# A change to a kernel

A Trainium2 kernel in Tile. Each change is traced through the code before it is run; then its result is given, and at the end why.

## The inputs

From the reference program:

~~~python
D_MODEL = 1024
BATCH = 1
SEQ = 256
DEPTH = 1
GRID_W = 64
CTX_LEN = 256
EPS = 1e-6
S5_WIDTH = D_MODEL // 2
S5_GROUP = 16
S5_GROUPS = S5_WIDTH // S5_GROUP
S5_STATE = 64
GDN_HEADS = 4
GDN_DK = 128
GDN_DV = 128
GDN_QK = GDN_HEADS * GDN_DK
GDN_V = GDN_HEADS * GDN_DV
GDN_CONV_CH = 2 * GDN_QK + GDN_V
CONV_K = 5
CHUNK = 64
N_EXPERTS = 32
TOP_K = 4
D_EXPERT = D_MODEL
SWIGLU_LIMIT = 7.0
SWIGLU_ALPHA = 1.702
N_BRANCH = 2
IN_SPLITS = (S5_WIDTH, GDN_CONV_CH, GDN_V, 2 * GDN_HEADS, 2 * GDN_HEADS, N_BRANCH * D_MODEL)
IN_COLS = sum(IN_SPLITS)
kernel_name = "hybrid_s5_gdn_moe_prefix_dit_block"
_first_inputs = setup_inputs
_narrow_inputs = setup_inputs
~~~

The reference program's inputs, by name, type and shape:

~~~text
x: float32 [1, 256, 1024]
c: float32 [1, 1024]
ctx: float32 [1, 256, 1024]
c_ctx: float32 [1024]
w_mod: float32 [1, 1024, 6144]
b_mod: float32 [1, 6144]
norm1: float32 [1, 1024]
w_in: float32 [1, 1024, 4624]
s5_lam_re: float32 [1, 2, 32, 64]
s5_lam_im: float32 [1, 2, 32, 64]
s5_log_step: float32 [1, 2, 32]
s5_b_re: float32 [1, 2, 32, 64, 16]
s5_b_im: float32 [1, 2, 32, 64, 16]
s5_c_re: float32 [1, 2, 32, 16, 64]
s5_c_im: float32 [1, 2, 32, 16, 64]
s5_d: float32 [1, 512]
s5_w_glu: float32 [1, 512, 512]
s5_b_glu: float32 [1, 512]
gdn_conv: float32 [1, 5, 1536]
gdn_a_log: float32 [1, 2, 4]
gdn_dt_bias: float32 [1, 2, 4]
gdn_norm: float32 [1, 128]
w_branch_a: float32 [1, 512, 1024]
w_branch_b: float32 [1, 512, 1024]
w_out: float32 [1, 1024, 1024]
norm2: float32 [1, 1024]
w_router: float32 [1, 1024, 32]
b_router: float32 [1, 32]
w_gate_up: float32 [1, 32, 1024, 2048]
b_gate_up: float32 [1, 32, 2048]
w_down: float32 [1, 32, 1024, 1024]
b_down: float32 [1, 32, 1024]
norm_f: float32 [1024]
~~~

## The kernel

This version passes the check below. Parts that the changes do not touch are left out, as marked.

~~~python
import math
from contextlib import ExitStack, contextmanager
import concourse.bass as bass
import concourse.tile as tile
from concourse import mybir
F32 = mybir.dt.float32
F32R = mybir.dt.float32r
I32 = mybir.dt.int32
U32 = mybir.dt.uint32
AF = mybir.ActivationFunctionType
OP = mybir.AluOpType
PSUM = bass.MemoryType.PSUM
DRAM = bass.MemoryType.DRAM
# ... lines 14 to 18 left out
def dram(ap, off, dims):
    return bass.AP(tensor=ap.tensor, offset=ap.offset + off, ap=dims)
class Kern:
    def __init__(self, tc, I, out):
        self.tc, self.nc, self.I, self.out = tc, tc.nc, I, out
    def build(self):
        with ExitStack() as es:
            tc = self.tc
            self.con = es.enter_context(tc.tile_pool(name="con", bufs=1))
            self.dr = es.enter_context(tc.tile_pool(name="dr", bufs=1, space=DRAM))
            self.ps = es.enter_context(tc.tile_pool(name="ps", bufs=2, space=PSUM))
# ... lines 30 to 34 left out
    TAGS = dict(s1=(1024, 2), s5=(512, 4), p5=(512, 3), g1=(1024, 2), g5=(512, 3), c2=(256, 4), rw=(544, 2), cs=(4, 3),
                sg=(256, 1), sd=(128, 1), kq=(1024, 1))
    REGS = ("H0", "H1", "R0", "R1", "R2", "R3", "U", "XC", "XL", "V", "Q", "PA", "PB", "GA", "K")
    def w(self, shape, name, tag=None, dt=F32):
        if tag is None:
            return self.con.tile(list(shape), dt, name=name)
        size, bufs = self.TAGS[tag]
        n = 1
        for x in shape[1:]:
            n *= x
        assert n <= size, (name, n)
        return self.wk.tile(list(shape), dt, name=name, tag=tag, bufs=bufs)
    def r(self, reg, name, dt=F32):
        assert reg in self.REGS
        return self.wk.tile([128, 2048], dt, name=name, tag="r" + reg, bufs=1)
# ... lines 50 to 52 left out
    def pt(self, tag, name="ps"):
        return self.ps.tile([128, 512], F32, name=name, tag=tag, bufs=2)
    rank = None
    def mm(self, out, lhsT, rhs, start, stop, **kw):
        with self.ranked():
            self.nc.tensor.matmul(out, lhsT, rhs, start=start, stop=stop, **kw)
    def tr(self, out, in_, ident):
        with self.ranked():
            self.nc.tensor.transpose(out, in_, ident)
# ... lines 62 to 68 left out
    def tt(self, out, a, b, op, eng=None):
        (eng or self.nc.vector).tensor_tensor(out, a, b, op=op)
    def act(self, out, in_, func, **kw):
        self.nc.scalar.activation(out, in_, func, **kw)
    def consts(self):
        nc, con, I = self.nc, self.con, self.I
        self.ident = con.tile([128, 128], F32, name="ident")
        nc.gpsimd.memset(self.ident, 0.0)
        nc.gpsimd.affine_select(self.ident, self.ident, pattern=[[-1, 128]], compare_op=OP.not_equal,
                                fill=1.0, base=0, channel_multiplier=1)
        self.ones = con.tile([128, 128], F32, name="ones")
        nc.gpsimd.memset(self.ones, 1.0)
        self.le = con.tile([128, 64], F32, name="le")
        self.st = con.tile([128, 64], F32, name="st")
        for d in range(2):
            s = slice(64 * d, 64 * d + 64)
            sg = 1 if d == 0 else -1
            nc.gpsimd.affine_select(self.le[s], self.ones[s, :64], pattern=[[sg, 64]], compare_op=OP.is_ge,
                                    fill=0.0, base=0, channel_multiplier=-sg)
            nc.gpsimd.affine_select(self.st[s], self.ones[s, :64], pattern=[[-sg, 64]], compare_op=OP.is_gt,
                                    fill=0.0, base=0, channel_multiplier=sg)
# ... lines 90 to 99 stand in the diff
    def smalls(self):
        nc = self.nc
        self.col = {}
        for n, k in self.VECS:
            self.col[n] = self.w([128, k], "col_" + n)
            (nc.sync if n in ("c", "c_ctx") else nc.scalar).dma_start(self.col[n], dram(self.I[n], 0, [[k, 128], [1, k]]))
        self.gnh = self.w([128, 1], "gnh")
        nc.vector.tensor_scalar(self.gnh, self.col["gdn_norm"], 0.5, None, op0=OP.mult)
    def front(self):
        tc, nc = self.tc, self.nc
# ... lines 110 to 116 left out
        for _ in range(self.WIN0):
# ... lines 118 to 126 left out
        step = dict(
            k=self.proj_k(), u=self.proj_u(), v=self.proj_v(), q=self.proj_q(), gate=self.gate(),
            mod=self.mod2(), br=self.br(), ba=self.branch_a())
        for x in self.ORDER.split():
            n, _, times = x.partition("*")
            n, _, pr = n.partition("@")
            for _ in range(int(times or 1)):
# ... lines 134 to 138 left out
                    next(step[n])()
                else:
                    getattr(self, n)()
                if pr:
                    tc.cur_priority = p0
        self.rank = None
        assert not any([list(x) for x in step.values()])
        self.gdn_scan()
        tc.cur_priority += 5000
# ... lines 148 to 154 stand in the diff
        self.sc = self.con.tile([128, 8, 34], F32, name="sc")
        nc.gpsimd.memset(self.sc, 0.0)
        self.act(self.sc[:, :, 1], self.col["c"], AF.Silu)
        self.act(self.sc[:, :, 2], self.col["c_ctx"], AF.Silu)
        w = I["w_mod"]
        def run(cb, nb, tag, regs=()):
            ps = []
            def step(j, b):
                if not ps:
                    ps.append(self.pt("o"))
                if (j, b) == ((0, 0) if nb == 1 else (4, 1)):
                    bm = self.w([128, 512], "modrow", tag)
                    nc.gpsimd.memset(bm, 0.0)
                    for x in range(2):
                        nc.scalar.dma_start(bm[x::32], dram(I["b_mod"], cb + 2048 * (x if nb == 2 else 0), [[512, 4], [1, 512]]))
                    ps.append(bm)
                p, bm = ps[0], ps[-1]
                t = self.r(regs[j], "wm") if j < len(regs) else self.ld("wm")
                nc.sync.dma_start(t, dram(w, j * 128 * 6144 + cb + b * 2048, [[6144, 128], [1, 2048]]))
                last = j == 7 and b == nb - 1
                for q in range(4):
                    self.mm(p[32 * q:32 * q + 32], self.sc[:, j, 1 - b:33 - b], t[:, 512 * q:512 * q + 512],
                            start=(j == 0 and b == 0), stop=last, tile_position=(0, 32 * q))
                if last:
                    self.modrow = bm
                    self.tt(bm, bm, p, OP.add)
                    if nb == 2:
                        self.modd = self.dr.tile([2, 4, 512], F32, name="modd")
# ... lines 183 to 186 left out
        for f in run(0, 1, "p5", ("R0", "R1", "H0", "H1", "GA")):
            f()
    def mod1_end(self):
# ... lines 190 to 192 left out
        for b in range(4):
            self.tr(p[:, 128 * b:128 * b + 128], self.modrow[:, 128 * b:128 * b + 128], self.ident)
        v = p.rearrange("p (b q r) -> p q b r", q=4, r=32)
        self.hsh = self.con.tile([128, 2, 8], F32, name="hsh")
        self.ha = self.con.tile([128, 2, 8], F32, name="ha")
# ... lines 198 to 205 left out
    def modvecs(self):
        nc = self.nc
        v = [[self.w([128, 512], nm, tag) for _ in range(2)]
             for nm, tag in (("gt1", "s5"), ("sh2", "s5"), ("a2", "p5"), ("n2", "g5"))]
        for h in range(2):
            for i in range(3):
                nc.scalar.dma_start(v[i][h], dram(self.modd, i * D + 512 * h, [[0, 128], [1, 512]]))
            nc.scalar.dma_start(v[3][h], dram(self.I["norm2"], 512 * h, [[0, 128], [1, 512]]))
            nc.vector.scalar_tensor_tensor(v[2][h], v[2][h], 1.0, v[3][h], op0=OP.add, op1=OP.mult)
        self.gt1, self.sh2, self.a2 = v[:3]
    def load_x(self):
        nc, I = self.nc, self.I
# ... lines 218 to 220 left out
        for a in range(2):
            nc.sync.dma_start(self.ct[:, a], dram(I["ctx"], 128 * D * a, [[D, 128], [1, D]]))
    def seat(self, c):
        return c if c < 4 else 4 + (c - 5) % 4
    def rows(self, eng, tile, ap, load):
        for t, a, b, off in ((0, 0, 128, 64), (1, 0, 64, 192), (1, 64, 128, 0)):
            x, v = dram(ap, off * D, [[D, b - a], [1, D]]), tile(t, a, b)
            eng.dma_start(v, x) if load else eng.dma_start(x, v)
    def load_h(self):
        nc, I = self.nc, self.I
# ... lines 231 to 238 left out
        xn = [self.r(n, "xn").rearrange("p (a d) -> p a d", a=2) for n in ("U", "XC")]
# ... lines 240 to 242 left out
        C, L = slice(0, 256), slice(256, 512)
        raw = [self.r("PA", "hraw0"), self.r("PB", "hraw1")]
        for j in range(8):
            p = self.pt("pg"[j % 2])
            for t in range(4):
                self.tr(p[:, 128 * t:128 * t + 128], xn[t // 2][:, t % 2, 128 * j:128 * j + 128],
                                    self.ident)
            self.act(part(raw, j), p, AF.Copy)
        def modulate():
            self.f = [self.r("H0", "h0"), self.r("H1", "h1")]
# ... lines 253 to 259 left out
    def lat(self):
# ... lines 261 to 273 left out
    def s5_load(self, part):
        nc, I = self.nc, self.I
        if part == 0:
            self.L = self.r("R2", "L")[:, :768].rearrange("p (a b) -> p a b", b=32)
            nc.sync.dma_start(self.L[:, 0], dram(I["s5_lam_re"], 0, [[32, 128], [1, 32]]))
            nc.sync.dma_start(self.L[:, 1], dram(I["s5_lam_im"], 0, [[32, 128], [1, 32]]))
            for a in range(2):
                nc.sync.dma_start(self.L[64 * a:64 * a + 64, 2], dram(I["s5_log_step"], 32 * a, [[0, 64], [1, 32]]))
            return
        self.raw = self.r("Q", "s5raw").rearrange("p (i x c) -> p i x c", i=4, c=16)
        for i, nm in enumerate(("s5_b_re", "s5_b_im", "s5_c_re", "s5_c_im")):
            nc.sync.dma_start(self.raw[:, i], dram(I[nm], 0, [[512, 128], [1, 512]]))
    def cmul(self, outr, outi, ar, ai, br, bi, tmp, eng=None):
        self.tt(outr, ar, br, OP.mult, eng)
        self.tt(tmp, ai, bi, OP.mult, eng)
        self.tt(outr, outr, tmp, OP.subtract, eng)
        self.tt(outi, ar, bi, OP.mult, eng)
        self.tt(tmp, ai, br, OP.mult, eng)
        self.tt(outi, outi, tmp, OP.add, eng)
    def s5_prep(self):
        nc, wk = self.nc, self.wk
        V = nc.vector
# ... lines 296 to 303 left out
        mag, ang, k, r, m, cs, sn, t0, t1, den = (new() for _ in range(10))
# ... lines 305 to 308 left out
        V.tensor_scalar(k, k, 12582912.0, None, op0=OP.add)
# ... lines 310 to 319 left out
        ar, ai, fr, fi = (new() for _ in range(4))
# ... lines 321 to 336 left out
        PW = self.r("R3", "PW")[:, :576].rearrange("p (c s g) -> p c s g", c=2, s=9)
# ... lines 338 to 342 left out
        for n in (1, 2, 4):
            x = slice(1, 1 + n)
            o = slice(1 + n, 1 + 2 * n)
            br = PW[:, 0, n:n + 1].to_broadcast([128, n, 32])
            bi = PW[:, 1, n:n + 1].to_broadcast([128, n, 32])
            self.cmul(PW[:, 0, o], PW[:, 1, o], PW[:, 0, x], PW[:, 1, x], br, bi, tmp[:, :n])
        self.A8 = self.con.tile([128, 3, 5, 32], F32, name="A8")
# ... lines 350 to 356 left out
        for c in range(2):
            pv = PW[:, c].rearrange("p s (d g) -> p d s g", d=2)
            V.tensor_copy(PD[:, c, 0], pv[:, 0])
            V.tensor_copy(PD[:, c, 1], pv[:, 1, ::-1])
        self.BB = self.w([128, 32, 2, 16], "BB", "s1")
        frb = fr[:, :, None].to_broadcast([128, 32, 16])
        fib = fi[:, :, None].to_broadcast([128, 32, 16])
        self.cmul(self.BB[:, :, 0], self.BB[:, :, 1], self.raw[:, 0], self.raw[:, 1], frb, fib,
                  self.w([128, 32, 16], "bbt", "s5"))
        self.PD = PD
    def s5_C(self):
        nc = self.nc
        CC = [self.w([128, 32, 16], "CC", "s5") for _ in range(3)]
        for t, i, x in zip(CC, (2, 2, 3), (1.0, -1.0, -1.0)):
            self.act(t, self.raw[:, i], AF.Copy, scale=x)
        self.CC, self.R = CC, {}
# ... lines 373 to 376 left out
    def eng(self, who, i):
        return self.nc.vector if who[i] == "V" else self.nc.gpsimd
    def s5_R(self, d, reg):
        CC = self.CC
        s0 = 0 if d == 0 else 1
        rr, ri = (self.r(x, f"R{d}") for x in reg)
        vr = rr.rearrange("p (g j c) -> p g j c", g=16, j=8)
        vi = ri.rearrange("p (g j c) -> p g j c", g=16, j=8)
        for hb in range(4):
            t4 = self.w([128, 4, 8, 16], "rtmp", "g5")
            eng = self.eng(self.ENG_R, 4 * d + hb)
            h = slice(4 * hb, 4 * hb + 4)
            gh = slice(16 * d + 4 * hb, 16 * d + 4 * hb + 4)
            self.tt(vr[:, h], self.bc(CC[0][:, gh]), self.pw(d, 0, s0, hb), OP.mult, eng)
            self.tt(t4, self.bc(CC[2][:, gh]), self.pw(d, 1, s0, hb), OP.mult, eng)
            self.tt(vr[:, h], vr[:, h], t4, OP.add, eng)
            self.tt(vi[:, h], self.bc(CC[2][:, gh]), self.pw(d, 0, s0, hb), OP.mult, eng)
            self.tt(t4, self.bc(CC[1][:, gh]), self.pw(d, 1, s0, hb), OP.mult, eng)
            self.tt(vi[:, h], vi[:, h], t4, OP.add, eng)
        self.R[d, 0] = rr.rearrange("p (g k) -> p g k", g=16)
# ... lines 397 to 437 stand in the diff
        v = self.PD[:, c, d, s0:s0 + 8, 4 * hb:4 * hb + 4].rearrange("p s g -> p g s")
        return v[:, :, :, None].to_broadcast([128, 4, 8, 16])
    def s5_P(self, d):
        nc = self.nc
        s0 = 1 if d == 0 else 0
        dst = [self.r(x, f"P{d}").rearrange("p (g n) -> p g n", g=16) for x in (("PA", "PB") if d == 0 else ("R2", "V"))]
        for hb in range(4):
            gh = slice(16 * d + 4 * hb, 16 * d + 4 * hb + 4)
            v = [self.w([128, 4, 8, 16], f"pt{i}", "s5") for i in range(3)]
            self.cmul(v[0], v[1], self.bc(self.BB[:, gh, 0]), self.bc(self.BB[:, gh, 1]),
                      self.pw(d, 0, s0, hb), self.pw(d, 1, s0, hb), v[2], self.eng(self.ENG_P, 4 * d + hb))
            for c in range(2):
                q = self.pt("s")
                for i in range(4):
                    self.tr(q[:, 128 * i:128 * i + 128], v[c][:, i].rearrange("p j c -> p (j c)"),
# ... lines 453 to 465 stand in the diff
    W_IN = dict(u=(0, 4), q=(2, 4), k=(4, 4), v=(6, 4), gate=(8, 4), br=(10, 16))
    LOOK = 1
    WIN0 = 2
    def win_order(self):
        left = {n: iter([c + x // 2 if x % 2 == 0 else None for x in range(b)]) for n, (c, b) in self.W_IN.items()}
        for x in self.ORDER.split():
            n, _, times = x.partition("*")
            n = n.partition("@")[0]
            for _ in range(int(times or 1)):
# ... lines 475 to 477 left out
    def win_load(self):
        c = next(self.wins, None)
        if c is not None:
            t = self.ld("win")
            self.nc.sync.dma_start(t, dram(self.I["w_in"], c * 128 * 2048, [[2048, 128], [1, 2048]]))
            self.winq.append((c, t.rearrange("p (x j c) -> p x j c", x=2, j=8)))
# ... lines 484 to 496 left out
    def proj_lat(self, n, b):
# ... lines 498 to 503 left out
        for js in (range(4), range(4, 8)):
            for j in js:
                self.mm(p, wh[j], self.hx2[j], start=(j == 0), stop=(j == 7), skip_group_check=True)
            for j in js:
                self.mm(p[:, :256], wl[j], self.hx2[j][:, :256], start=False, stop=(j == 7), skip_group_check=True)
        return p[:, :256], p[:, 256:]
    def proj_u(self):
        nc = self.nc
        us = self.dr.tile([4, 128, 8, 64], F32, name="us")
        ut = []
# ... lines 514 to 522 stand in the diff
            for j in range(8):
                jj = 7 - j
                nc.scalar.dma_start(self.U[16 * jj:16 * jj + 16], dram(us, j * 64, [[512, 16], [8192, 32], [1, 64]]))
        return (lambda b=b: step(b) for b in range(5))
    def ba_load(self):
        w = self.wba = self.w([128, 8, 32], "wba", "c2")
        self.nc.sync.dma_start(w.rearrange("p j c -> p (j c)"), dram(self.I["w_in"], 18 * 128 * 2048, [[256, 128], [1, 256]]))
    def proj_ba(self):
        w = self.wba
        p = self.pt("p")
        for i in range(2):
            for q in range(4):
                self.mm(p[32 * q:32 * q + 32], w[:, 2 * q + i], self.h[2 * q + i], start=(i == 0), stop=(i == 1),
                        tile_position=(0, 32 * q))
        self.baT = self.w([128, 512], "baT", "g5")
        self.act(self.baT, p, AF.Copy)
    def conv(self, nm, c0, dst, h):
        nc = self.nc
        rows = slice(4, 8) if nm == "q" else slice(0, 8)
        nr = rows.stop - rows.start
        rt = self.raws[h % 2]
        if nm == "q":
            a, b = (x.rearrange("p (r t) -> p r t", t=64) for x in self.proj_lat("q", h))
            self.act(rt[:, rows, 2:66], a, AF.Copy)
            self.tt(rt[:, rows, 2:66], rt[:, rows, 2:66], b, OP.add)
        else:
            pv = self.proj_cm(nm, h).rearrange("p (r t) -> p r t", t=64)
            self.act(rt[:, rows, 2:66], pv, AF.Copy)
            self.act(rt[:, 1:4, 0:2], pv[:, 0:3, 62:64], AF.Copy)
            self.act(rt[:, 0:3, 66:68], pv[:, 1:4, 0:2], AF.Copy)
        blk = (c0 - 512) // 128 + h
        acc = self.w([128, 8, 64], "cacc", "p5")
        for k in range(5):
            sc = self.col["gdn_conv"][:, k * 12 + blk:k * 12 + blk + 1]
            if k == 0:
                self.act(acc[:, rows], rt[:, rows, 0:64], AF.Copy, scale=sc)
# ... lines 559 to 565 left out
    def l2(self, nm, dst, n):
# ... lines 567 to 576 left out
        for h in range(4):
            p = self.pt("g")
            for t in range(nt):
                self.mm(p[:, 128 * t:128 * t + 128], rn[:, nt * h + t:nt * h + t + 1].to_broadcast([128, 128]), self.ident,
# ... lines 581 to 597 left out
    def l2q(self):
# ... lines 599 to 613 left out
    def gate(self):
        def step(h):
            x, y = self.proj_lat("gate", h)
            gx, th = (self.w([128, 256], n, "p5") for n in ("gx", "gth"))
            self.act(gx, x, AF.Copy)
# ... lines 619 to 622 left out
    def br(self):
        self.gs, self.gsr = [], []
        def step(b):
            if b % 8 == 0:
                g = self.r(("PA", "PB")[b // 8], "gs").rearrange("p (b t) -> p b t", b=8)
                self.gsr.append(g)
                self.gs += [g[:, i] for i in range(8)]
            x, y = self.proj_lat("br", b)
            self.act(self.gs[b], x, AF.Copy)
# ... lines 632 to 634 left out
    def branch_a(self):
        nc, I = self.nc, self.I
        wa = []
        def step(b):
            if b == 0:
                for _ in range(2):
                    t = self.ld("wa")
                    wa.extend([t[:, :D], t[:, D:]])
                for q in range(4):
                    gm = (q % 2) * 2 + q // 2
                    nc.sync.dma_start(wa[q], dram(I["w_branch_a"], gm * 16 * D, [[64 * D, 8], [D, 16], [1, D]]))
# ... lines 646 to 655 left out
    def s5_in(self, d, P):
# ... lines 657 to 660 left out
        for c in range(2):
            for hb in range(2):
                p = self.pt("s")
                for s in range(8):
                    g2 = 8 * hb + s
                    for par in range(2):
                        self.mm(p[64 * par:64 * par + 64, 64 * s:64 * s + 64],
                                P[c][:, g2, 64 * par:64 * par + 64], self.U[:, 2 * g2 + par],
                                start=True, stop=True)
                pv = p.rearrange("p (s k) -> p k s", s=8)
                g = slice(8 * hb, 8 * hb + 8)
                self.act(XC[:, :, d, c, g], pv[:, 0:32], AF.Copy)
                if d == 0:
                    self.act(XL[:, 1:32, d, c, g], pv[:, 32:63], AF.Copy)
                    self.act(XL[:, 0:1, d, c, g], pv[:, 63:64], AF.Copy)
                else:
                    self.act(XL[:, 0:31, d, c, g], pv[:, 33:64], AF.Copy)
                    self.act(XL[:, 31:32, d, c, g], pv[:, 32:33], AF.Copy)
    def s5_scan(self):
# ... lines 680 to 683 left out
        tmp = self.r("PA", "sct").rearrange("p (d i n c g) -> p d i n c g", d=2, i=2, c=2, g=16)
        tmp = [[tmp[:, d, i] for i in range(2)] for d in range(2)]
        for lv in range(5):
            n = 16 >> lv
            st = 1 << lv
            for d in range(2):
# ... lines 690 to 696 left out
                ar = A8[:, 0, lv, d][:, None, None, :].to_broadcast([128, n, 2, 16])
                self.tt(t1[:, :n], E, ar, OP.mult, ENG[d])
                for c in range(2):
                    ai = A8[:, 2 - c, lv, d][:, None, :].to_broadcast([128, n, 16])
# ... lines 701 to 705 left out
    def s5_steps(self):
# ... lines 707 to 717 left out
        ar = A8[:, 0, 0][:, :, None, :].to_broadcast([128, 2, 2, 16])
        ai = A8[:, 2:0:-1, 0].rearrange("p c d g -> p d c g")
        for s in range(1, 32):
            X0, X1 = at(s - 1, 32 - s), at(s, 31 - s)
            self.tt(u1, X0, ar, OP.mult, G)
            self.tt(u2, X0[:, :, ::-1], ai, OP.mult, G)
            self.tt(X1, X1, u1, OP.add, G)
            self.tt(X1, X1, u2, OP.add, G)
    def s5_out(self):
        nc, wk, I = self.nc, self.wk, self.I
        z = self.w([128, 8, 8, 16], "z", "s1")
# ... lines 729 to 740 stand in the diff
                    for c in range(2):
                        for cg in range(4):
                            par, g2 = cg // 2, 2 * slot + cg % 2
                            r = slice(64 * par, 64 * par + 64)
                            o = p[32 * cg:32 * cg + 32, 128 * sl:128 * sl + 128]
                            self.mm(o, self.XL[r, :, d, c, g2], self.R[d, c][r, g2],
                                    start=False, stop=(sl == 3 and d == 1 and c == 1), skip_group_check=True)
            pv = p.rearrange("p (s i c) -> p i s c", s=4, i=8)
            self.act(z[:, :, 4 * b:4 * b + 4], pv, AF.Gelu_apprx_tanh)
        self.z = z
    def s5_glu(self):
        nc, I, z = self.nc, self.I, self.z
        self.zT = self.w([128, 4, 256], "zT", "s1")
        zv = self.zT.rearrange("p q (c i) -> p i q c", i=8)
        for b in range(2):
            p = self.pt("p")
            for i in range(4):
                self.tr(p[:, 128 * i:128 * i + 128], z[:, 4 * b + i].rearrange("p s c -> p (s c)"), self.ident)
            for i in range(4):
                self.act(zv[:, 4 * b + i], p[:, 128 * i:128 * i + 128].rearrange("p (q c) -> p q c", q=4), AF.Copy)
# ... lines 761 to 763 left out
        for q in range(4):
            gm = (q % 2) * 2 + q // 2
            nc.sync.dma_start(wg[q], dram(I["s5_w_glu"], gm * 16 * 512, [[64 * 512, 8], [512, 16], [1, 512]]))
            nc.sync.dma_start(bg[:, q:q + 1], dram(I["s5_b_glu"], gm * 16, [[64, 8], [1, 16], [1, 1]]),
                              allow_slow_non_contiguous=True)
# ... lines 769 to 771 left out
        for t in range(2):
# ... lines 773 to 776 left out
            for q in range(4):
                gm = (q % 2) * 2 + q // 2
                self.act(g[:, q], p.rearrange("p (s m c) -> p m s c", m=4, c=16)[:, gm], AF.Copy)
            gl.append(g)
        for hf in range(2):
            p = self.pt("p")
            for q2 in range(2):
                for t in range(2):
                    self.tr(p[:, 256 * q2 + 128 * t:256 * q2 + 128 * t + 128],
                                        gl[t][:, 2 * hf + q2].rearrange("p s c -> p (s c)"), self.ident)
            for q2 in range(2):
                q = 2 * hf + q2
# ... lines 789 to 791 left out
    def gdn_e(self):
        nc, wk, I = self.nc, self.wk, self.I
        V = nc.vector
        p = self.pt("g")
        for c in range(8):
            for d in range(2):
                x = 64 * self.seat((c + d) % 8)
                self.mm(p[64 * d:64 * d + 64, 16 * c:16 * c + 16], self.baT[:, x:x + 64],
                        self.eye, start=True, stop=True)
# ... lines 801 to 805 left out
        braw, araw, beta, g, t0, t1, t2, t3 = (new() for _ in range(8))
        pv = p[:, :128].rearrange("p (c x) -> p x c", x=16)
        al = self.w([128, 2, 4], "al")
        for d in range(2):
            s = slice(64 * d, 64 * d + 64)
            V.tensor_copy(braw[s].rearrange("p (h c) -> p h c", h=4), pv[s, 4 * d:4 * d + 4])
            V.tensor_copy(araw[s].rearrange("p (h c) -> p h c", h=4), pv[s, 8 + 4 * d:12 + 4 * d])
            nc.sync.dma_start(al[s, 0], dram(I["gdn_a_log"], 4 * d, [[0, 64], [1, 4]]))
            nc.sync.dma_start(al[s, 1], dram(I["gdn_dt_bias"], 4 * d, [[0, 64], [1, 4]]))
        V.tensor_scalar(beta, braw, -87.0, None, op0=OP.max)
        self.act(beta, beta, AF.Exp, scale=-1.0)
        V.tensor_scalar(beta, beta, 1.0, None, op0=OP.add)
        V.reciprocal(beta, beta)
        h8 = lambda a: a.rearrange("p (h c) -> p h c", h=4)
        b8 = lambda a: a[:, :, None].to_broadcast([128, 4, 8])
# ... lines 821 to 826 left out
        V.tensor_scalar(t2, t1, 2.0, None, op0=OP.add)
# ... lines 828 to 833 left out
        V.scalar_tensor_tensor(t3, t3, 1.0, t1, op0=OP.add, op1=OP.mult)
        V.tensor_scalar(t0, t0, 0.0, None, op0=OP.max)
        V.scalar_tensor_tensor(t0, t3, 2.0, t0, op0=OP.mult, op1=OP.add)
        V.scalar_tensor_tensor(h8(g), h8(t0), -1.0, b8(ea), op0=OP.mult, op1=OP.mult)
        p = self.pt("g")
        for d in range(2):
            s = slice(64 * d, 64 * d + 64)
            self.mm(p[s, 0:32], self.le[s], g[s], start=True, stop=True)
            self.mm(p[s, 32:64], self.st[s], g[s], start=True, stop=True)
        eg, ekd, beg = (new() for _ in range(3))
# ... lines 844 to 847 left out
        for d in range(2):
            s = slice(64 * d, 64 * d + 64)
# ... lines 850 to 853 left out
        stb = self.st[:, None, :].to_broadcast([128, 8, 64])
        for h in range(4):
            G = self.eng(self.ENG_E, h)
            hs = slice(8 * h, 8 * h + 8)
            W = self.w([128, 8, 64], "W", "g5")
            self.tt(W, g[:, hs, None].to_broadcast([128, 8, 64]), stb, OP.mult, G)
            pd = self.pt("g")
            for d in range(2):
                s = slice(64 * d, 64 * d + 64)
# ... lines 863 to 869 left out
        nc, V, A = self.nc, self.nc.vector, self.gd[0]
# ... lines 871 to 905 left out
    def gdn_b0(self):
        nc = self.nc
        V, G = nc.vector, nc.gpsimd
        A, beta, g, eg, ekd, beg, dl = self.gd
        V.tensor_scalar(beta, beta, 0.5, None, op0=OP.mult)
        self.vb = vb = [self.r(x, "vb").rearrange("p (x h v) -> p x h v", x=4, h=4) for x in ("R2", "XC")]
        self.kd = kd = [self.r(x, "kd").rearrange("p (x v) -> p x v", v=128) for x in ("XL", "U")]
# ... lines 913 to 933 left out
        lat = lambda v, d, hb: v.rearrange("p (h c) -> p h c", h=4)[64 * d:64 * d + 64, 2 * hb:2 * hb + 2, 4 - d:8 - d, None] \
            .to_broadcast([64, 2, 4, 64])
        bc = lambda v: v[:, None, None, :].to_broadcast([64, 2, 4, 64])
        kq = self.w([128, 16, 64], "kq", "kq")
        H = [slice(0, 64), slice(64, 128)]
# ... lines 939 to 966 left out
        self.qg, self.kq = qg, kq
    def gdn_b1(self):
        nc = self.nc
        V, G = nc.vector, nc.gpsimd
# ... lines 971 to 990 left out
        XB = []
# ... lines 992 to 1004 left out
        slot = lambda h, x: XB[h // 2][:, 8 * (h % 2) + x]
# ... lines 1006 to 1019 left out
    def gdn_scan(self):
        tc, nc, V = self.tc, self.nc, self.nc.vector
        vb, kd, nW, qg, kq, dl = self.gb
# ... lines 1023 to 1026 left out
        H = [slice(0, 64), slice(64, 128)]
        HD = [(h, d) for h in range(4) for d in range(2)]
        for step in range(8):
            lat = step >= 4
# ... lines 1031 to 1042 left out
            if lat:
                for h, d in HD:
                    t, par = self.place(ch[d])
# ... lines 1046 to 1062 left out
            if lat:
                for h, d in HD:
                    t, par = self.place(ch[d])
# ... lines 1066 to 1078 left out
        nc, V = self.nc, self.nc.vector
# ... lines 1080 to 1085 left out
        on = self.w([128, 4, 128], "on", "g5")
# ... lines 1087 to 1098 left out
        V, ts = self.nc.vector, slice(128 * t, 128 * t + 128)
# ... lines 1100 to 1108 left out
    def merge(self):
        nc, wk, I = self.nc, self.wk, self.I
        V = nc.vector
# ... lines 1112 to 1120 left out
        for _ in range(self.NPRE):
# ... lines 1122 to 1131 left out
        ps = [[self.pt(tag) for _ in range(2)] for tag in "gp"]
# ... lines 1133 to 1159 left out
        nc, I, V = self.nc, self.I, self.nc.vector
# ... lines 1161 to 1185 left out
    def moe_stream(self):
        I = self.I
# ... lines 1188 to 1221 left out
        tc, nc, I = self.tc, self.nc, self.I
        V = nc.vector
# ... lines 1224 to 1274 left out
        V.tensor_reduce(es_, ew, op=OP.add, axis=mybir.AxisListType.X)
# ... lines 1276 to 1373 left out
    def overflow(self, pos, cmb, cnt, io64):
        tc, nc, I = self.tc, self.nc, self.I
        V = nc.vector
        assert not self.wq
        self.WREG = [r for r in self.WREG if r not in ("GA", "R3")]
        ci = self.con.tile([1, NE], I32, name="ci")
        cm = self.con.tile([1, 1], F32, name="cm")
        cmi = self.con.tile([1, 1], I32, name="cmi")
# ... lines 1382 to 1385 left out
        with tc.If(most > CAP):
            cd = self.dr.tile([NE, 1], I32, name="cd")
            pcd = self.dr.tile([NE, 128, 4], F32, name="pcd")
# ... lines 1389 to 1395 left out
            V.tensor_copy(row.rearrange("p (n s) -> p n s", s=CAP), self.ident[:4, :4, None].to_broadcast([4, 4, CAP]))
            with tc.For_i(0, NE, 1) as e:
                c1 = self.con.tile([1, 1], I32, name="c1")
# ... lines 1399 to 1419 left out
class Expert:
    HALF = [slice(0, 64), slice(64, 128)]
# ... lines 1422 to 1436 left out
    def swiglu(self):
        k, V, pz = self.k, self.k.nc.vector, self.pz
        gt = k.w([128, 512], "gt", "s5")
        sg = k.w([128, 512], "sgm2", "p5")
        self.ut = ut = k.w([128, 512], "ut2", "s5")
        V.tensor_scalar(gt, pz[0], 7.0, None, op0=OP.min)
        k.act(sg, gt, AF.Sigmoid, scale=1.702)
        V.tensor_scalar(ut, pz[1], 7.0, -7.0, op0=OP.min, op1=OP.max)
        V.scalar_tensor_tensor(ut, ut, 1.0, gt, op0=OP.add, op1=OP.mult)
        k.tt(ut, ut, sg, OP.mult)
    def down(self):
# ... lines 1448 to 1451 left out
        uv = self.ut.rearrange("p (c r) -> p r c", r=4)
        for r in range(4):
            k.tr(pa[:, 128 * r:128 * r + 128], uv[:, r], k.ident)
        aT = k.w([128, 4, 128], "aT", "s5")
        k.act(aT.rearrange("p q s -> p (q s)"), pa, AF.Copy)
        for fb in range(4):
            w = self.wdn(fb)
            for f2 in range(2):
                hf, x = fb // 2, 2 * (fb % 2) + f2
                for dh, r in enumerate(self.HALF):
                    k.mm(pd[r], aT[:, x, 64 * hf:64 * hf + 64], w(2 * f2 + dh), start=False, stop=(fb == 3 and f2 == 1))
    def weigh(self):
        k, V = self.k, self.k.nc.vector
        od = k.w([128, 512], "od", "s5")
        V.scalar_tensor_tensor(od, self.pd, self.cs, k.gt2, op0=OP.mult, op1=OP.mult)
# ... lines 1467 to 1470 left out
        k.act(oh, od, AF.Copy)
        k.tt(ol, od, oh.bitcast(F32), OP.subtract)
    def scatter(self):
        k = self.k
        oh, ol = self.od
        for t in (1, 0):
            ps = [k.pt("s"), k.pt("s")]
            for o, last in ((oh, False), (ol, True)):
                for dh, r in enumerate(self.HALF):
                    k.mm(ps[dh], self.ST[r, 128 * t:128 * t + 128], o[r], start=not last, stop=last)
            for dh in range(2):
                yv = k.x1[:, t, 512 * dh:512 * dh + 512]
                k.tt(yv, yv, ps[dh], OP.add)
_INS = ['x', 'c', 'ctx', 'c_ctx', 'w_mod', 'b_mod', 'norm1', 'w_in', 's5_lam_re', 's5_lam_im', 's5_log_step',
        's5_b_re', 's5_b_im', 's5_c_re', 's5_c_im', 's5_d', 's5_w_glu', 's5_b_glu', 'gdn_conv', 'gdn_a_log',
        'gdn_dt_bias', 'gdn_norm', 'w_branch_a', 'w_branch_b', 'w_out', 'norm2', 'w_router', 'b_router',
        'w_gate_up', 'b_gate_up', 'w_down', 'b_down', 'norm_f']
def lay_w_in(np, a):
    a = a[0].reshape(8, 128, 4624)
    m = np.concatenate([a[:, :, :2560], a[:, :, 2576:]], axis=2).reshape(8, 128, 18, 2, 128)
    return np.concatenate([m.transpose(2, 1, 3, 0, 4).ravel(), a[:, :, 2560:2592].transpose(1, 0, 2).ravel()])
# ... lines 1492 to 1497 stand in the diff
    s5_b_re=lambda np, a: a.reshape(32, 128, 16).transpose(1, 0, 2),
    s5_b_im=lambda np, a: a.reshape(32, 128, 16).transpose(1, 0, 2),
    s5_c_re=lambda np, a: a.reshape(32, 2, 16, 64).transpose(1, 3, 0, 2).reshape(128, 32, 16),
    s5_c_im=lambda np, a: a.reshape(32, 2, 16, 64).transpose(1, 3, 0, 2).reshape(128, 32, 16),
)
def kernel(**inputs):
    import numpy as _np
    import concourse.bacc as _bacc
    from concourse.bass_utils import run_bass_kernel_spmd as _run
    nc = _bacc.Bacc("TRN2", target_bir_lowering=False, num_devices=1, dynamic_dma_scratch_size=1024)
# ... lines 1508 to 1518 left out
~~~

## The check

Each version is built for the chip and then run in the instruction-level simulator with its race detector on. The run must end, and the outputs must be finite and agree with the reference within bounds. A version can fail by a data race, a semaphore race, a deadlock, NaN or inf, wrong values, a read of memory that it has not written, or a refusal by the build. The simulator fills memory that was never written with NaN and refuses most reads of bytes that still belong to an earlier tile. Tile gives a tile its slot at its first write; tiles of one tag take their slots in the order in which the code first writes them, while other ready work may be reordered; a deadlock over slots is found when the kernel is built.

## Change 1, to the kernel above

~~~diff
--- before.py
+++ after.py
@@ -90,10 +90,14 @@
         self.up = con.tile([128, 128], F32, name="up")
         nc.gpsimd.affine_select(self.up, self.ones, pattern=[[1, 128]], compare_op=OP.is_gt,
                                 fill=0.0, base=0, channel_multiplier=-1)
-        self.eye = con.tile([128, 16], F32, name="eye")
-        nc.vector.tensor_copy(self.eye, self.ident[:, 0:16])
-        for cg in range(1, 4):
-            self.tt(self.eye, self.eye, self.ident[:, 32 * cg:32 * cg + 16], OP.add)
+        self.eye2 = []
+        for i in range(2):
+            e = con.tile([128, 16], F32, name=f"eye{i}")
+            nc.vector.tensor_copy(e, self.ident[:, 16 * i:16 * i + 16])
+            for cg in range(1, 4):
+                self.tt(e, e, self.ident[:, 32 * cg + 16 * i:32 * cg + 16 * i + 16], OP.add)
+            self.eye2.append(e)
+        self.eye = self.eye2[0]
         self.mhalf = con.tile([128, 16], F32, name="mhalf")
         nc.gpsimd.memset(self.mhalf, -0.5)
     VECS = [("c", 8), ("c_ctx", 8), ("norm1", 8), ("gdn_conv", 60), ("gdn_norm", 1)]
@@ -148,7 +152,7 @@
         self.merge()
     ENG_P, ENG_R, ENG_E = "GVGVVGVV", "GGGGGGGG", "VVVV"
     ORDER = """proj_ba u*5 mod*2 gdn_e k mod k mod k mod k mod s5_in0 s5_in1 s5_scan l2k gdn_a s5_R1 s5_steps
-        v mod v mod v mod v mod s5_K s5_T lat q mod q mod q mod q mod l2q mod*2 s5_out gdn_b0
+        v mod v mod v mod v mod s5_K lat q mod q mod q mod q mod l2q mod*2 s5_out gdn_b0
         gate@1000*4 br@3000*16 gdn_b1 s5_glu@500 ba@500*8"""
     def mod1(self):
         nc, I, wk = self.nc, self.I, self.wk
@@ -397,41 +401,35 @@
         self.R[d, 1] = ri.rearrange("p (g k) -> p g k", g=16)
     def s5_K(self):
         nc, V = self.nc, self.nc.vector
+        BZ = self.r("PA", "BZ").rearrange("p (x c h) -> p x c h", x=32, c=2)
+        V.memset(BZ, 0.0)
+        H = [slice(64 * s, 64 * s + 64) for s in range(2)]
+        for s in range(2):
+            self.act(BZ[H[s], :, :, 16 * s:16 * s + 16], self.BB[H[s]], AF.Copy)
         KS = self.r("H0", "KS")
-        KS = [KS[:, 960 * b:960 * b + 960].rearrange("p (s k) -> p s k", s=4) for b in range(2)]
-        dsk = self.w([128, 8], "dsk")
-        V.memset(dsk, 0.0)
-        for cg in range(4):
-            gm = (cg % 2) * 2 + cg // 2
-            nc.sync.dma_start(dsk[32 * cg:32 * cg + 16], dram(self.I["s5_d"], gm * 16, [[1, 16], [64, 8]]),
-                              allow_slow_non_contiguous=True)
-        kd = self.dr.tile([32, 4, 8, 240], F32, name="kd")
-        for b in range(2):
-            for d in range(2):
-                q = self.pt("s")
-                for sl in range(4):
-                    slot = 4 * b + sl
-                    for c in range(2):
-                        for cg in range(4):
-                            par, g2 = cg // 2, 2 * slot + cg % 2
-                            r = slice(64 * par, 64 * par + 64)
-                            m = 32 if c == 0 else 16
-                            lw = self.BB[r, 16 * d + g2].rearrange("p x c -> p (x c)")[:, 16 * c:16 * c + m]
-                            self.mm(q[32 * cg:32 * cg + m, 128 * sl:128 * sl + 128], lw, self.R[d, c][r, g2],
-                                    start=(c == 0), stop=(c == 1), skip_group_check=True)
-                qv = q.rearrange("p (s k) -> p s k", s=4)
-                k0 = KS[b][:, :, 112:128]
+        self.KS = KS = [KS[:, 960 * s:960 * s + 960].rearrange("p (s k) -> p s k", s=4) for s in range(2)]
+        dsk = self.w([128, 4], "dsk")
+        nc.sync.dma_start(dsk, dram(self.I["s5_d"], 0, [[4, 128], [1, 4]]))
+        for d in range(2):
+            ps = [self.pt("s") for _ in range(2)]
+            for b in range(4):
+                for c in range(2):
+                    for q in range(4):
+                        for s in range(2):
+                            self.mm(ps[s][32 * q:32 * q + 32, 128 * b:128 * b + 128], BZ[H[s], 16 * d + 4 * b + q, c],
+                                    self.R[d, c][H[s], 4 * b + q], start=(c == 0), stop=(c == 1), skip_group_check=True)
+            for s in range(2):
+                qv = ps[s].rearrange("p (s k) -> p s k", s=4)
+                k0 = KS[s][:, :, 112:128]
                 if d == 0:
-                    self.act(KS[b][:, :, 112:240], qv, AF.Copy)
-                    dd = self.w([128, 4, 16], "dd")
-                    self.tt(dd, dsk[:, 4 * b:4 * b + 4, None].to_broadcast([128, 4, 16]),
-                            self.eye[:, None, :].to_broadcast([128, 4, 16]), OP.mult)
+                    self.act(KS[s][:, :, 112:240], qv, AF.Copy)
+                    dd = self.w([128, 4, 16], f"dd{s}")
+                    self.tt(dd, dsk[:, :, None].to_broadcast([128, 4, 16]),
+                            self.eye2[s][:, None, :].to_broadcast([128, 4, 16]), OP.mult)
                     self.tt(k0, k0, dd, OP.add)
                 else:
-                    self.act(KS[b][:, :, 0:112], qv[:, :, 0:112], AF.Copy)
+                    self.act(KS[s][:, :, 0:112], qv[:, :, 0:112], AF.Copy)
                     self.tt(k0, k0, qv[:, :, 112:128], OP.add)
-            nc.scalar.dma_start(kd[:, :, 4 * b:4 * b + 4].rearrange("h c s k -> c h (s k)"), KS[b].rearrange("p s k -> p (s k)"))
-        self.kd_dram = kd
     def bc(self, x):
         return x[:, :, None, :].to_broadcast([128, 4, 8, 16])
     def pw(self, d, c, s0, hb):
@@ -453,13 +451,6 @@
                                         self.ident)
                 self.act(dst[c][:, 4 * hb:4 * hb + 4], q.rearrange("p (g n) -> p g n", g=4), AF.Copy)
         return dst
-    def s5_T(self):
-        nc, kd = self.nc, self.kd_dram
-        self.T = [self.r(x, "T").rearrange("p (g k) -> p g k", g=16) for x in ("H0", "H1")]
-        for hf, eng in ((0, nc.scalar), (1, nc.scalar)):
-            for j in range(8):
-                eng.dma_start(self.T[hf][16 * (7 - j):16 * (7 - j) + 16],
-                              dram(kd, 3840 * hf + 16 * (7 - j), [[7680, 16], [240, 16], [1, 128]]))
     def split(self, hi, lo, x):
         self.act(hi, x, AF.Copy)
         self.tt(lo, x, hi.bitcast(F32), OP.subtract)
@@ -514,9 +505,12 @@
         def step(b):
             if b == 0:
                 ut.append(self.r("XL", "ut").rearrange("p (b j c) -> p b j c", b=4, j=8))
+                self.ul = self.w([128, 4, 8, 32], "ul", "kq")
             if b < 4:
                 p = self.proj_cm("u", b)
-                self.act(ut[0][:, b], p.rearrange("p (c j) -> p j c", j=8), AF.Copy)
+                pv = p.rearrange("p (c j) -> p j c", j=8)
+                self.act(ut[0][:, b], pv, AF.Copy)
+                self.act(self.ul[:, b], pv[:, :, 32:], AF.Copy)
                 nc.scalar.dma_start(us[b], ut[0][:, b])
                 return
             self.U = self.r("U", "U").rearrange("p (g c) -> p g c", g=32)
@@ -729,12 +723,13 @@
         for b in range(2):
             p = self.pt("s")
             for sl in range(4):
-                slot = 4 * b + sl
-                for cg in range(4):
-                    g = 4 * slot + (cg % 2) * 2 + cg // 2
-                    o = p[32 * cg:32 * cg + 32, 128 * sl:128 * sl + 128]
-                    self.mm(o, self.U[:, g, 32:64], self.T[cg // 2][:, 8 * (cg % 2) + slot],
-                            start=(sl == 0), stop=False, skip_group_check=True, tile_position=(0, 32 * cg))
+                for j in range(8):
+                    for cg in range(4):
+                        g = 4 * (4 * b + sl) + (cg % 2) * 2 + cg // 2
+                        r = slice(32 * (g % 8 // 2), 32 * (g % 8 // 2) + 32)
+                        self.mm(p[32 * cg:32 * cg + 32, 128 * sl:128 * sl + 128], self.ul[r, g // 8, j],
+                                self.KS[g % 2][r, g // 8, 112 - 16 * j:240 - 16 * j],
+                                start=(sl == 0 and j == 0), stop=False, skip_group_check=True)
             for sl in range(4):
                 slot = 4 * b + sl
                 for d in range(2):
@@ -1492,6 +1487,7 @@
 LAYOUT = dict(
     {n: (lambda np, a: a.reshape(-1, 128).T) for n in ("c", "c_ctx", "norm1", "gdn_conv", "gdn_norm")},
     w_in=lay_w_in,
+    s5_d=lambda np, a: a.reshape(4, 128).T,
     s5_lam_re=lambda np, a: a.reshape(32, 128).T,
     s5_lam_im=lambda np, a: a.reshape(32, 128).T,
     s5_log_step=lambda np, a: a.reshape(32, 2).T,
~~~

### Trace

1. The diff, hunk by hunk.
- `consts`: `eye` becomes `eye2[0]`, `eye2[1]`, tiles `eye0`, `eye1` in `con`.
- `ORDER`: `s5_T` dropped.
- `s5_K`: new `BZ` in tag `rPA`; `KS` in `rH0` indexed by parity `s`; `dsk` now [128, 4]; two PSUM tiles of tag `s` per `d`; `dd0`, `dd1`; DRAM tile `kd` removed.
- `s5_T`: removed, with its tiles in `rH0`, `rH1`.
- `proj_u`: new `ul`, tag `kq`, and a second ScalarE copy out of `p`.
- `s5_out`: first matmul loop reads `ul` and `KS` in 32-partition slices, eight `j` per group, no `tile_position`.
- `LAYOUT`: `s5_d` transposed to [128, 4].

2. Masks. `eye2[i][p, c]` is 1 where p = 32·cg + 16·i + c. `eye2[0]` equals the old `eye`, so `gdn_e` is unchanged. The last slice is cg=3, i=1: columns 112:128, inside `ident`.

3. `BZ`. 32·2·h = 2048 gives h = 32. `V.memset(BZ, 0.0)` covers every byte. Partitions 0-63 then get `BB` in columns 0:16, and partitions 64-127 in columns 16:32, shape [64, 32, 2, 16] on both sides. The index `16 * d + 4 * b + q` ends at 31. Does `rPA` (one slot) lock? Earlier holders are `hraw0`, `P0` and `sct`. Of these, `sct` belongs to `s5_scan`, ahead of `s5_K` in `ORDER`. The next holder is `gs` in `br`, and the readers of `BZ` are only the `s5_K` matmuls, which need `R`, not `gs`. Whether `gdn_a` holds `PA` is in lines left out.

4. `s5_K` matmuls. Row tile is `H[s]` and the output is `ps[s]`, so rows 0-63 write one bank and rows 64-127 the other. Tag `s` has `bufs=2`: d=0 takes both slots, and d=1 gets them after the copies into `KS`, which wait on nothing from d=1. Written bits, quadrant q: b=0, c=0 clears and overwrites columns 0:128; c=1 adds; b=1, c=0 clears the bank's bits again after b=0 has finished. Matmuls complete in program order, so each 128-column group closes before the next opens. All four quadrants and 512 columns are written before `qv` is read.

5. `KS` values. For group g = 2·g2 + s with g2 = 4b + q, `KS[s][32q + 16s + c, b]` holds the kernel, and the other 16 rows of the quadrant are zero from the zero half of `BZ`. `ul[p, b]` holds channel 128b + p, which is group 8b + p//16. Rows 32q..32q+31 therefore hold groups 8b + 2q and 8b + 2q + 1, and g = 8b + 2q + s matches `r = 32 * (g % 8 // 2)`, `g // 8`, `g % 2`. `dsk[p, b]` is `s5_d[128b + p]` after the new layout, and `eye2[s]` selects rows 32q + 16s + c. Columns 112:240 are written at d=0 and 0:112 at d=1, so all 240 are written. The window `112 - 16 * j` runs from 112:240 (j=0) to 0:128 (j=7). The old `T` row block jj = 7 − j read `kd` from offset 16·jj = 112 − 16j against `U` rows filled from `ut[..., j]`, so the pairing is preserved.

6. `ul`. `p` is [128, 512], so `pv` is [128, 8, 64] and `pv[:, :, 32:]` is [128, 8, 32], the chunks the old `U[:, g, 32:64]` used. The size is 4·8·32 = 1024, meeting `kq=(1024, 1)` exactly. The slot is shared with `kq` of `gdn_b0`. `ul` is released after the `s5_out` matmuls, and `ORDER` has `s5_out gdn_b0`, so the printed lines give a wait and no cycle. Both copies out of `p` are on ScalarE, after the matmuls.

7. `rH0`. `KS` now lives until `s5_out`, as `T[0]` did in the same tag. `KS` takes the slot at the point it did before. `rH1` is held for less time. The removed DRAM round trip carried only waits from `KS` to `T`; Tile now draws `KS` to the `s5_out` matmuls directly.

8. First loop of `s5_out`, by hand. b=0, sl=0, j=0:
- cg=0: g=0, rows 0:32, output partitions 0:32, columns 0:128.
- cg=1: g=2, rows 32:64, output 32:64.
- cg=2: g=1, rows 0:32, output 64:96.
- cg=3: g=3, rows 32:64, output 96:128.

For sl=1, g = 4, 6, 5, 7 and the rows are 64:96, 96:128, 64:96, 96:128, columns 128:256. For sl=2, g = 8, 10, 9, 11 and the rows are back at 0:32 and 32:64. For sl=3 the rows are 64 and 96 again; b=1 repeats the pattern. Both operands start on the same partition, a multiple of 32. The written bits hold: `start=(sl == 0 and j == 0)` clears each quadrant once, later column groups overwrite at j=0 and add afterwards.

9. Do two row tiles meet in one bank and quadrant? Within one sl, each quadrant is fed by a single row tile: quadrant 0 by rows 0:32, quadrant 1 by rows 32:64. At the step from sl=0, j=7 to sl=1, j=0, quadrant 0 of `p` is written by row tile 0 and, four instructions later, by row tile 64; quadrant 3 goes from row tile 32 to row tile 96. Both are 32×32 tiles, 128 fp32 columns each, in the one tile `p = self.pt("s")`. The Trainium skill, "PSUM — Partial Sum Buffer", states that two TensorE writes from different row tiles of one tiling mode into one bank and quadrant collide, that disjoint columns do not help, and that software must synchronise them. The Trainium skill, "TensorE: Matmul & The Clock Gate", states that such tiles run concurrently, starting a few nanoseconds apart; program order of start and end does not keep them from overlapping. Tile gives two TensorE instructions queue order only. No line between the sl trips places a wait, and all operands (`ul`, `KS`) are ready beforehand.

10. Why the old code did not meet this. Its first loop contracted over all 128 rows. In its second loop, `par = cg // 2` fixes the row tile per quadrant: quadrants 0 and 1 from rows 0:64, quadrants 2 and 3 from rows 64:128. In `s5_out`, the new first loop is the only place where a quadrant changes row tile within one mode, three times per b.

11. Legality of operands at partition 96 without `tile_position`. The position must follow the operands' start partitions, 0/32/64/96, and these do. The old `s5_K` wrote `q[96:128]` with no explicit position. Whether the builder derives a row position of 96 unaided, the Trainium skill does not say.

12. Weighing. Indices, shapes, written bits and first writes close in steps 2 to 8, and no slot cycle shows in the printed lines. The fault found is step 9: unordered TensorE writes from different row tiles into one bank and quadrant, present in the instruction stream on every schedule. A build refusal over the row-96 position would come earlier but rests on unseen builder behaviour. The forecast is a PSUM bank conflict reported at the first sl boundary of `s5_out`.

Verdict before the run: it fails with a data race (chance of passing: 27 in 100).

### Result

The version failed with a data race.

~~~text
PsumBankConflict: PSUM bank conflict (core 0): PE WRITE(ps_1955) and the earlier PE WRITE(ps_1955) both use PSUM bank 6, partitions 0-31, and nothing orders them: the earlier instruction is PE instruction #790 and engine PE is only synchronized with PE instructions through #764. PSUM collision: two Tensor Engine matmuls from different row tiles (stationary operands at SBUF partitions 0 and 64, tiling mode 32x32) write the same PSUM bank quadrant (partitions 0-31 and 0-31) without ordering. The PE array runs different row tiles of one tiling mode concurrently; on trn2 this is NRT error 1004 (PSUM_COLLISION) at 4 or more fp32 columns per matmul and silently wrong sums at 1-2 columns.
Prior Instruction I-1984 :  PE Matmult out=[dt.float32@ps_1955_set:[[512, 32], [1, 128]]] in=[dt.float32@KS_1584_set:[[2048, 32], [1, 128]], dt.float32@ul_605_set+224:[[1024, 32], [1, 32]]] start_tensor_calc=False stop_tensor_calc=False tile_size=(32, 32) tile_position=(0, 0) 
Current Instruction I-1988 :  PE Matmult out=[dt.float32@ps_1955_set+128:[[512, 32], [1, 128]]] in=[dt.float32@KS_1584_set+131184:[[2048, 32], [1, 128]], dt.float32@ul_605_set+65536:[[1024, 32], [1, 32]]] start_tensor_calc=False stop_tensor_calc=False tile_size=(32, 32) tile_position=(64, 0) 
~~~

## Trying a fix

Step 9 found this: in ps_1955, bank 6, partitions 0-31, I-1984 comes from row tile (0, 0) and I-1988 from (64, 0). The row tile follows slot parity, so each bank needs slots of one parity, in both matmul loops and in the copy to z.

~~~diff
--- before.py
+++ after.py
@@ -726,5 +726,5 @@
                 for j in range(8):
                     for cg in range(4):
-                        g = 4 * (4 * b + sl) + (cg % 2) * 2 + cg // 2
+                        g = 4 * (2 * sl + b) + (cg % 2) * 2 + cg // 2
                         r = slice(32 * (g % 8 // 2), 32 * (g % 8 // 2) + 32)
                         self.mm(p[32 * cg:32 * cg + 32, 128 * sl:128 * sl + 128], self.ul[r, g // 8, j],
@@ -732,5 +732,5 @@
                                 start=(sl == 0 and j == 0), stop=False, skip_group_check=True)
             for sl in range(4):
-                slot = 4 * b + sl
+                slot = 2 * sl + b
                 for d in range(2):
                     for c in range(2):
@@ -742,5 +742,5 @@
                                     start=False, stop=(sl == 3 and d == 1 and c == 1), skip_group_check=True)
             pv = p.rearrange("p (s i c) -> p i s c", s=4, i=8)
-            self.act(z[:, :, 4 * b:4 * b + 4], pv, AF.Gelu_apprx_tanh)
+            self.act(z[:, :, b::2], pv, AF.Gelu_apprx_tanh)
         self.z = z
     def s5_glu(self):
~~~

With slot = 2 * sl + b, `g % 8 // 2` is 2 * b + cg % 2, so each quadrant of a bank keeps one row tile through the first loop. The second loop still fixes it by `par`. The copy puts slots b, b+2, b+4, b+6 at their old places in `z`, each once. No tile or matmul is added. The remaining risks are the strided output of the copy and a value error that the conflict hid; both look small. Chance of passing: 88 in 100.

The patched version passed the check.

The pass confirms that no unordered pair of row tiles is left that the check reports, and that the outputs agree with the reference; the patched version was not run on a chip. The patch cures the fault by placing the slots in other banks. It adds no wait and keeps `ul`, `KS` and the dropped DRAM round trip, so no part of the change is given up. Between the two matmul loops the rows still change, as in quadrant 2 of b=0 from rows 0:32 to rows 64:128; that is a change of tiling mode, and the rule is about row tiles of one mode. The check reports nothing there.

## Why change 1 failed

The rule stands in the message and on the PSUM page that step 9 names, which agree: matmuls from different row tiles of one tiling mode may not write one bank and quadrant unsynchronised, disjoint columns included. At 128 columns a chip would be harmed too, with error 1004 (not run).

Before the change, the first loop of `s5_out` contracted over all 128 rows, so it had no second row tile.

The trace in hindsight. Step 9 decided it, on the row numbers of step 8: it named the reported pair and the first sl boundary.

The refusal that steps 11 and 12 allowed for did not come: both versions were built, with matmuls on rows 96:128 in them. The values traced in steps 2 to 8 were first compared with the reference in the run of the patched version, and it passed; only the order of the slots over the banks had changed. That pass also shows that the question whether `gdn_a` holds `PA`, which step 3 left to left-out lines, and the shape of `p`, which step 6 took without `proj_cm`, bring no failure.

To carry over. When a change slices matmul operands into row tiles of fewer than 128 partitions, list the operand start partition for each output bank and quadrant across every loop boundary. A change of row tile within one tiling mode in one bank and quadrant, with nothing that orders the two writes, is a collision even where the columns differ.
